# A change to a kernel

A Trainium2 kernel in raw Bass. Each change is traced through the code before it is run; then its result is given, and at the end why.

## The inputs

From the reference program:

~~~python
D_MODEL = 1024
BATCH = 1
SEQ = 512
DEPTH = 1
CHUNK = 64
EPS = 1e-6
MIX_WIDTH = D_MODEL
POOL_WIDTH = MIX_WIDTH // 2
POOL_WINDOWS = (2, 4, 8, 16)
N_POOL_GROUPS = len(POOL_WINDOWS)
POOL_GROUP = POOL_WIDTH // N_POOL_GROUPS
ATTN_WIDTH = MIX_WIDTH - POOL_WIDTH
HEAD_DIM = 64
N_HEADS = ATTN_WIDTH // HEAD_DIM
IDX_HEADS = 8
IDX_DIM = 64
TOPK_MAX = 256
Q_BLOCK = 128
PEER_HEADS = 8
PEER_KEYS = 128
PEER_EXPERTS = PEER_KEYS * PEER_KEYS
PEER_QDIM = 256
PEER_TOPK = 16
PEER_BLOCK = 128
NEG = -1e30
IN_SIZES = (POOL_WIDTH, ATTN_WIDTH, ATTN_WIDTH, ATTN_WIDTH, IDX_HEADS * IDX_DIM, IDX_DIM, IDX_HEADS)
IN_WIDTH = sum(IN_SIZES)
IN_SPLITS = tuple(int(s) for s in np.cumsum(IN_SIZES)[:-1])
kernel_name = "hymba_pool_dsa_peer_block"
_drawn_inputs = setup_inputs
def setup_inputs(seed: int = 0) -> dict:
    key = jax.random.key(seed)
    ks = jax.random.split(key, 18)
    f32 = jnp.float32
    L = DEPTH
    D = D_MODEL
    def nrm(k, shape, std):
        return std * jax.random.normal(k, shape, f32)
    def gain(k, shape):
        return 1.0 + 0.1 * jax.random.normal(k, shape, f32)
    return {
        "x": jax.random.normal(ks[0], (BATCH, SEQ, D), f32),
        "c": jax.random.normal(ks[1], (BATCH, D), f32),
        "ada_w": nrm(ks[2], (L, D, 6 * D), 0.5 * D ** -0.5),
        "ada_b": nrm(ks[3], (L, 6 * D), 0.02),
        "norm1_g": gain(ks[4], (L, D)),
        "w_in": nrm(ks[5], (L, D, IN_WIDTH), D ** -0.5),
        "pool_w": nrm(ks[6], (L, N_POOL_GROUPS, POOL_GROUP, POOL_GROUP), POOL_GROUP ** -0.5),
        "pool_scale": gain(ks[7], (L, POOL_WIDTH)),
        "pool_out_g": gain(ks[8], (L, POOL_WIDTH)),
        "q_norm_g": gain(ks[9], (L, HEAD_DIM)),
        "k_norm_g": gain(ks[10], (L, HEAD_DIM)),
        "attn_out_g": gain(ks[11], (L, N_HEADS, HEAD_DIM)),
        "w_out": nrm(ks[12], (L, MIX_WIDTH, D), MIX_WIDTH ** -0.5),
        "norm2_g": gain(ks[13], (L, D)),
        "peer_wq": nrm(ks[14], (L, D, PEER_HEADS * PEER_QDIM), D ** -0.5),
        "peer_subkeys": nrm(ks[15], (L, PEER_HEADS, 2, PEER_KEYS, PEER_QDIM // 2), (PEER_QDIM // 2) ** -0.5),
        "peer_u": nrm(ks[16], (L, PEER_EXPERTS, D), D ** -0.5),
        "peer_v": nrm(ks[17], (L, PEER_EXPERTS, D), PEER_HEADS ** -0.5),
    }
def setup_inputs(seed=0):
    import zlib
    import numpy as np
    out = dict(_drawn_inputs(seed))
    spreads = {}
    factors = {'pool_out_g': 2.667, 'q_norm_g': 4.266, 'k_norm_g': 4.186, 'norm2_g': 2.742}
    for name, (base, spread) in spreads.items():
        noise = np.random.default_rng([zlib.crc32(name.encode()), seed]).standard_normal(out[name].shape)
        drawn = base * np.exp(spread * noise) if base else spread * noise
        out[name] = __import__('jax').numpy.asarray(drawn.astype(out[name].dtype))
    for name, factor in factors.items():
        out[name] = (out[name] * factor).astype(out[name].dtype)
    return out
~~~

## The kernel

This version passes the check below. Parts that the changes do not touch are left out, as marked.

~~~python
from contextlib import ExitStack
import numpy as np
import concourse.bass as bass
from concourse import mybir
ALU = mybir.AluOpType
ACT = mybir.ActivationFunctionType
F32 = mybir.dt.float32
U32 = mybir.dt.uint32
AX_X = mybir.AxisListType.X
P = 128
D = 1024
KT = D // P
SEQ = 512
NT = SEQ // P
HEADS = 8
HD = 64
TOPK = 128
WIN = (2, 4, 8, 16)
EPS = 1e-6
MASKED = 1e30
TAKEN = -3e38
PH = 8
PK = 16
SLOTS = PH * PK
NB = 4
W_IN = 2632
IN_CHUNKS = 6
IN_ORDER = (0, 1, 2, 5, 3, 4)
LAST = W_IN - 5 * 512
ITEMS = (IN_CHUNKS - 1) * NT
R_C, R_ADAB, R_N1, R_N2, R_OG, R_QG, R_KG, NROWS = 0, 8, 56, 64, 72, 80, 81, 82
C_ID, C_DIST, C_IOTA, C_HK, NCST = 0, 128, 640, 656, 672
IDX, TOP, ATT, END, PEER, PIECES = 0, 9, 26, 36, 46, 67
ATT_TURN, X2, XN2, H2T, H2 = END + 2, END + 6, END + 7, END + 8, END + 9
OUT_PROJ = (END, END + 1, END + 4, END + 5)
SPLIT = PEER + 9
QI_BEHIND = {X2: 0, PEER + 4: 1, PEER + 5: 2, PEER + 6: 3}
WEIGHT = [5] * TOP + [8] * (ATT - TOP) + [10] * (END - ATT) + [14] * (PEER - END) + [16] * (PIECES - PEER)
def constants():
    p = np.arange(P)[:, None].astype(np.float64)
    t = np.arange(P)[None, :].astype(np.float64)
    out = np.zeros((P, NCST + 12 * P))
    out[:, C_ID:C_ID + P] = p == t
    out[:, C_DIST:C_DIST + SEQ] = np.abs(p - (np.arange(SEQ)[None, :] - (SEQ - P)))
    out[:, C_IOTA:C_IOTA + 16] = np.arange(16)
    out[:, C_HK:C_HK + 8] = -(HD ** -0.5) * 2.0 ** np.arange(1, 9)
    out[:, C_HK + 8:C_HK + 16] = 1.0
    for g, w in enumerate(WIN):
        near = (p <= t) & (t - p < w)
        first = near / np.minimum(t + 1, w) - (p == t)
        later = near / w - (p == t)
        before = (t - (p - P) < w) / w
        for n, m in enumerate((first, later, before)):
            at = NCST + (n * 4 + g) * P
            out[:, at:at + P] = m
    return out.astype(np.float32)
def hymba_block(nc, x, c, ada_w, ada_b, norm1_g, w_in, pool_w, pool_scale, pool_out_g, q_norm_g,
                k_norm_g, attn_out_g, w_out, norm2_g, peer_wq, peer_subkeys, peer_u, peer_v, const,
                out):
    spill = nc.dram_tensor("spill", (NT, 3, P, SEQ), F32).ap()
    x2_dram = nc.dram_tensor("x2_dram", (SEQ, D), F32).ap()
    with ExitStack() as ctx:
        def sb(name, shape, dt=F32):
            return ctx.enter_context(nc.sbuf_tensor(name, shape, dt))
        def bank(name):
            return ctx.enter_context(nc.psum_tensor(name, [P, 512], F32))
        def sem(name):
            return ctx.enter_context(nc.semaphore(name))
# ... lines 69 to 79 left out
        gate2 = sb("gate2", [P, D])
# ... lines 81 to 86 left out
        prT = sb("prT", [P, 2, 512])
# ... lines 88 to 104 left out
        A = [bank("A0"), bank("A1")]
        T = [bank("T0"), bank("T1")]
        B = [bank("B0"), bank("B1")]
        acc = [bank("acc0"), bank("acc1")]
        ident = cst[:, C_ID:C_ID + P]
# ... lines 110 to 133 left out
        gate1 = [wk[:, :], attT[:, :]]
# ... lines 135 to 177 left out
        mixed = sem("mixed")
        mixed_squared = sem("mixed_squared")
        mixed_taken = sem("mixed_taken")
        qi_done = sem("qi_done")
        qi_taken = sem("qi_taken")
        gains_in = sem("gains_in")
        wout_gated = sem("wout_gated")
        row_ready = sem("row_ready")
        row_taken = sem("row_taken")
        dotted = sem("dotted")
        relu_done = sem("relu_done")
        relu_used = sem("relu_used")
        logits = sem("logits")
        biased = sem("biased")
        expd = sem("expd")
        probT = sem("probT")
        probT_taken = sem("probT_taken")
        pv_done = sem("pv_done")
        att_read = sem("att_read")
# ... lines 197 to 216 left out
        gelu_done = sem("gelu_done")
        wts_ready = sem("wts_ready")
        diag_ready = sem("diag_ready")
        fin_ready = sem("fin_ready")
        dve_step = sem("dve_step")
        act_step = sem("act_step")
        pool_step = sem("pool_step")
        stream = [("ada", 0, 2), ("ada", 1, 0), ("ada", 2, 1), ("ada", 3, 2), ("in", 0, 0), ("in", 1, 1),
                  ("ada", 4, 2), ("in", 3, 3), ("ada", 5, 2), ("in", 2, 0), ("ada", 6, 2), ("ada", 7, 2),
                  ("in", 4, 1), ("ada", 8, 2), ("ada", 9, 2), ("in", 5, 0), ("ada", 10, 2), ("ada", 11, 2)]
        in_buffer = {b: [(kind, m) for kind, m, o in stream if o == b] for b in range(4)}
        at_stream = {(kind, m): (b, in_buffer[b].index((kind, m)) + 1) for kind, m, b in stream}
        BY_POOL = (1, 6, 7)
        DVE_ADA_AT = {0: 4, 1: 5, 10: 8, 12: 9, 15: 10, 17: 11}
        ADA_AT = {2: 4, 3: 5, 8: 6, 10: 7, 11: 8, 14: 9, 16: 10, 17: 11}
        GAINS_AT = 10
        MODS_AT = 17
        ROW_AT = 18
        TURN_X = 2 * NT
        def width(ch):
            return 512 if ch < 5 else LAST
        def item(i):
            return IN_ORDER[i // NT], i % NT
        def chunk_loaded(eng, kind, m):
            b, count = at_stream[kind, m]
            eng.wait_ge(chunk_in[b], 16 * count)
            return chunks[b]
        def partial_made(eng, a):
            eng.wait_ge(partial_ready[a % 2], a // 2 + 1)
        def is_turned(i):
            return 0 <= i < ITEMS and item(i)[0] in (1, 2, 5)
        def normed_count(i):
            return sum(is_turned(m) for m in range(i % 2, i + 1, 2))
        def taken_count(i):
            return sum(item(m)[0] in (0, 3) for m in range(i % 2, i + 1, 2))
        def item_left(eng, i):
            if is_turned(i):
                eng.wait_ge(normed_ready[i % 2], normed_count(i))
            else:
                eng.wait_ge(item_taken[i % 2], taken_count(i))
        def pooled_at(i):
            return (i - 2) // 2 if i in (2, 4, 6, 8) else None
        def mix_at(i):
            return (i - 3) // 2 if i in (3, 5, 7, 9) else None
        def poolturn_at(i):
            return (i - 4) // 2 if i in (4, 6, 8, 10) else None
        def keys_at(i):
            return i - 16 if 16 <= i < 20 else None
# ... lines 265 to 273 left out
        def turns_before(i):
            n = len([m for m in range(i - 1) if is_turned(m)])
            items = [t for t, (ch, _) in enumerate(turn_plan) if ch in (1, 2, 5)]
            return TURN_X + items[n - 1] + 1
        stage_plan = [("q", j) if ch == 1 else ("pool", j) for ch, j in turn_plan if ch in (1, "pool")]
        SLAB = {"q": 0, "pool": 2}
        TURNS = TURN_X + len(turn_plan)
        def keys_of(j):
            return (j + 1) * P
# ... lines 283 to 295 left out
        def _(sp):
# ... lines 297 to 310 left out
            def load_chunk(n):
                kind, m, b = stream[n]
                before = in_buffer[b][:at_stream[kind, m][1] - 1]
                if before:
                    was, o = before[-1]
                    sp.wait_ge(*((partial_ready[o % 2], o // 2 + 1) if was == "ada" else (projected, NT * (o + 1))))
                if kind == "ada":
                    src, w = ada_w[0, :, m * 512:(m + 1) * 512], 512
# ... lines 319 to 327 left out
            sp.dma_start(poolw, pool_w[0].rearrange("g c d -> c g d")).then_inc(pool_in, 16)
            sp.dma_start(pscale, pool_scale[0:1, :].broadcast_to([P, 512])).then_inc(pool_in, 16)
            for n in range(4, 8):
                load_chunk(n)
# ... lines 332 to 336 left out
            def load_queries(j):
                if j == 0:
                    for b in range(3):
                        sp.wait_ge(spilled[b], 16 * len(stage_plan[b::3]))
                    for n in (0, 2):
                        sp.dma_start(tile_in[:, n, :], spill[0, n]).then_inc(tile_loaded, 16)
                    return
                sp.wait_ge(out_proj, j)
                sp.dma_start(tile_in[:, :, :], spill[j].rearrange("a p n -> p a n")).then_inc(tile_loaded, 16)
            def load_x(j):
                if j == 0:
                    sp.wait_ge(projected, ITEMS)
                else:
                    sp.wait_ge(x2_saved, 16 * j)
                    sp.wait_ge(xn2_ready, j)
                    sp.wait_ge(x2_squared, j)
                sp.dma_start(xt, x[0, j * P:(j + 1) * P, :]).then_inc(xt_loaded, 16)
            wq_v = peer_wq[0].rearrange("(k p) n -> p k n", p=P)
            def load_wq(g):
                sp.dma_start(wq_sb[:, g, :, :], wq_v[:, :, g * 512:(g + 1) * 512]).then_inc(wq_in[g], 16)
# ... lines 357 to 365 left out
            def finish_tile(j):
                if j == 0:
                    for b in range(2):
                        sp.wait_ge(qi_saved[b], 32)
                else:
                    sp.wait_ge(out_saved, 16 * j)
                sp.dma_start(fin[:, :], x2_dram[j * P:(j + 1) * P, :]).then_inc(fin_loaded, 16)
# ... lines 373 to 393 left out
        def _(pool):
            steps = 0
            pool.wait_ge(scol_ready, 1)
            for a in BY_POOL:
                w = chunk_loaded(pool, "ada", a)
                if a >= 2:
                    pool.wait_ge(modcol_ready, a - 1)
                nc.gpsimd.tensor_tensor(w, w, scol.unsqueeze(2).broadcast_to([P, KT, 512]), ALU.mult).then_inc(pool_step, 1)
                for half in (4, 2, 1):
                    steps += 1
# ... lines 404 to 407 left out
            for half in range(2):
                pool.wait_ge(row_taken, half + 1)
                pool.wait_ge(gains_in, KT)
                w = wout_sb[:, :, half * 512:(half + 1) * 512]
                nc.gpsimd.tensor_tensor(w, w, gate1[half].unsqueeze(1).broadcast_to([P, KT, 512]),
                                        ALU.mult).then_inc(wout_gated, 1)
            def gather(table, buf, landed, used, s):
                if s >= NB:
                    pool.wait_ge(used, s - NB + 1)
                    pool.wait_ge(landed[s % NB], 16 * (s // NB))
                j, r = divmod(s, SLOTS)
                pool.indirect_dma_start(
                    buf[s % NB], None, table,
                    bass.IndirectOffsetOnAxis(ap=eid[:, j % 2, r:r + 1], axis=0),
                ).then_inc(landed[s % NB], 16)
# ... lines 423 to 432 left out
        def _(pe):
            mm = nc.tensor.matmul
            pe.wait_ge(rows_in, 16 * 10)
            pe.wait_ge(cst_in, 16)
            nc.tensor.transpose(acc[1][:, 0:NROWS], prm[0:NROWS, :], ident[0:NROWS, 0:NROWS]).then_inc(rowsT_ready, 1)
            def ada_cols(a):
                partial_made(pe, a)
                for b in range(4):
                    last = mm(modcol[:, 4 * a + b:4 * a + b + 1], partial[:, a % 2, b * P:(b + 1) * P], ones[:, :],
                              start=True, stop=True)
                last.then_inc(modcol_ready, 1)
# ... lines 444 to 446 left out
            def turn_bank(n, src, blocks=4):
                if n >= 2:
                    pe.wait_ge(turn_taken, n - 1)
                for b in range(blocks):
                    last = nc.tensor.transpose(T[n % 2][:, b * P:(b + 1) * P], src[:, b * P:(b + 1) * P], ident)
                last.then_inc(turned, 1)
            def turn_x(j):
                pe.wait_ge(xn_ready, j + 1)
                for half in range(2):
                    turn_bank(2 * j + half, x_all[:, j, half * 512:(half + 1) * 512])
# ... lines 457 to 459 left out
            for i in range(ITEMS + 2):
# ... lines 461 to 478 left out
                if (j := pooled_at(i)) is not None:
# ... lines 480 to 483 left out
                    for g in range(4):
# ... lines 485 to 487 left out
                        if j >= 1:
                            last = mm(o, u_all[:, j - 1, g * P:(g + 1) * P], bands[:, 8 + g, :], start=False, stop=True)
                    last.then_inc(pooled, 1)
                if (j := mix_at(i)) is not None:
                    pe.wait_ge(pooled_taken, j + 1)
                    pe.wait_ge(poolw_ready, 1)
                    if j >= 1:
                        pe.wait_ge(mixed_taken, j)
                    for g in range(4):
                        last = mm(B[1][:, g * P:(g + 1) * P], pooled_sb[:, g * P:(g + 1) * P],
                                  poolw[:, g * P:(g + 1) * P], start=True, stop=True)
                    last.then_inc(mixed, 1)
                if (j := poolturn_at(i)) is not None:
                    pe.wait_ge(mixed_taken, j + 1)
                    turn_bank(turns, pool_n)
                    turns += 1
                if keys_at(i) is not None:
                    g = keys_at(i)
                    pe.wait_ge(sk_in, 16)
                    turn_bank(turns, sk_raw[:, 4 * g:4 * g + 4, :].rearrange("p b n -> p (b n)"))
                    turns += 1
                if ROW_AT <= i < ROW_AT + 4:
                    r = i - ROW_AT
                    pe.wait_ge(mod_taken, 1)
                    if r >= 1:
                        pe.wait_ge(row_taken, r)
                    col = (g1c, g2c)[r // 2]
                    for b in range(4):
                        k = 4 * (r % 2) + b
                        last = mm(acc[0][:, b * P:(b + 1) * P], col[:, k:k + 1].broadcast_to([P, P]), ident,
                                  start=True, stop=True)
                    last.then_inc(row_ready, 1)
            def front_piece(j, i):
                W = keys_of(j)
                qT, qiT, plT = (tile_in[:, n, :] for n in range(3))
                if i < TOP:
                    if j == 0 or i >= 8:
                        return
                    if i == 0:
# ... lines 527 to 530 left out
                    o = HD * (i % 2)
                    mm(A[i % 2][:, 0:W], qiT[o:o + HD, (i // 2) * P:(i // 2 + 1) * P], kidxT[o:o + HD, 0:W],
                       start=True, stop=True).then_inc(dotted, 1)
                elif ATT <= i < END:
                    h = i - ATT
                    if h < HEADS:
                        if h == 0:
                            if j == 0:
                                item_left(pe, ITEMS - 2)
                                item_left(pe, ITEMS - 1)
                                pe.wait_ge(tile_loaded, 32)
                            else:
                                pe.wait_ge(relu_done, 8 * j)
                        if h >= 2:
                            pe.wait_ge(biased, 8 * j + h - 1)
                        o = HD * (h % 2)
                        mm(A[h % 2][:, 0:W], qT[o:o + HD, (h // 2) * P:(h // 2 + 1) * P], keysT[o:o + HD, h // 2, 0:W],
                           start=True, stop=True).then_inc(logits, 1)
                    if 1 <= h <= HEADS:
                        h -= 1
                        pe.wait_ge(expd, 8 * j + h + 1)
                        if h < 2:
                            pe.wait_ge(turn_taken, TURNS)
                            if j >= 1:
                                pe.wait_ge(h2_ready, 2 * j)
                        else:
                            pe.wait_ge(probT_taken, 8 * j + h - 1)
                        for b in range(j + 1):
                            last = nc.tensor.transpose(T[h % 2][:, b * P:(b + 1) * P], pr[:, h % 2, b * P:(b + 1) * P], ident)
                        last.then_inc(probT, 1)
                        h += 1
                    if h >= 2:
                        h -= 2
                        pe.wait_ge(probT_taken, 8 * j + h + 1)
                        if h == 0 and j >= 1:
                            pe.wait_ge(att_read, j)
                        for b in range(j + 1):
                            last = mm(B[0][:, h * HD:(h + 1) * HD], prT[:, h % 2, b * P:(b + 1) * P],
                                      vals[:, b, h * HD:(h + 1) * HD], start=(b == 0), stop=(b == j))
                        last.then_inc(pv_done, 1)
                elif i == ATT_TURN:
                    pe.wait_ge(att_ready, j + 1)
                    pe.wait_ge(probT_taken, 8 * j + 8)
                    for b in range(4):
                        last = nc.tensor.transpose(T[0][:, b * P:(b + 1) * P], score[:, b * P:(b + 1) * P], ident)
                    last.then_inc(attT_ready, 1)
                elif i in OUT_PROJ:
                    part = OUT_PROJ.index(i)
                    if part == 0:
                        pe.wait_ge(biased, 8 * j + 8)
                        pe.wait_ge(wout_gated, 2)
                    if part == 2:
                        pe.wait_ge(attT_taken, j + 1)
                    for k in (2 * part, 2 * part + 1):
                        src = plT[:, k * P:(k + 1) * P] if k < 4 else attT[:, (k - 4) * P:(k - 3) * P]
                        for half in range(2):
                            last = mm(A[half][:, :], src, wout_sb[:, k, half * 512:(half + 1) * 512],
                                      start=(k == 0), stop=(k == KT - 1))
                    if part == 3:
                        last.then_inc(out_proj, 1)
                elif i == H2T:
                    pe.wait_ge(xn2_ready, j + 1)
                    for b in range(KT):
                        last = nc.tensor.transpose(T[b // 4][:, (b % 4) * P:(b % 4 + 1) * P],
                                                   front[:, 1 + j % 2, b * P:(b + 1) * P], ident)
                        if b % 4 == 3:
                            last.then_inc(xn2T, 1)
                elif i == H2:
                    for half in range(2):
                        pe.wait_ge(h2T_ready, 2 * j + half + 1)
                        for b in range(4):
                            k = 4 * half + b
                            last = nc.tensor.transpose(T[half][:, b * P:(b + 1) * P], h2T[:, k * P:(k + 1) * P], ident)
                        last.then_inc(h2_turned, 1)
                elif i >= PEER:
                    g, b = divmod(i - PEER, 4)
                    if b == 0 and 1 <= g <= 4:
                        n = 4 * j + g - 1
                        pe.wait_ge(pq_taken, n + 1)
# ... lines 610 to 613 left out
                        for m in range(4):
                            last = mm(A[(g - 1) % 2][:, m * P:(m + 1) * P], prT[:, 0, m * P:(m + 1) * P],
                                      skT[:, 4 * (g - 1) + m, :], start=True, stop=True)
                        last.then_inc(pscores, 1)
                    if g < 4:
# ... lines 619 to 622 left out
                                pe.wait_ge(pq_taken, 4 * j + g)
                        for k in range(KT):
                            last = mm(B[1][:, b * P:(b + 1) * P], wq_sb[:, g, k, b * P:(b + 1) * P],
                                      h2T[:, k * P:(k + 1) * P], start=(k == 0), stop=(k == KT - 1))
                        if b == 3:
                            last.then_inc(pq_done, 1)
            def qi_block(b):
                w = chunk_loaded(pe, "in", IN_CHUNKS - 1)
                if b == 0:
                    pe.wait_ge(row_taken, 4)
                    pe.wait_ge(mod_taken, 1)
                if b >= 2:
                    pe.wait_ge(qi_taken, b - 1)
                for k in range(KT):
                    last = mm(acc[b % 2][:, 0:SEQ - P], w[:, k, b * P:(b + 1) * P], hT[:, k, P:SEQ],
                              start=(k == 0), stop=(k == KT - 1))
                last.then_inc(qi_done, 1)
            for i in range(SPLIT):
                front_piece(0, i)
                if i in QI_BEHIND:
                    qi_block(QI_BEHIND[i])
            for s in range(NT * SLOTS + PK):
                m = s - PK
                if m >= 0:
                    j, r = divmod(m, SLOTS)
                    if r == 0 and j == 0:
                        pe.wait_ge(qi_taken, 4)
                    if r == 0 and j >= 1:
                        pe.wait_ge(fin_ready, j)
                    pe.wait_ge(diag_ready, m + 1)
                    pe.wait_ge(v_landed[m % NB], 16 * (m // NB + 1))
                    for half in range(2):
                        last = mm(acc[half][:, :], diag[:, m % NB, :], vbuf[m % NB][:, half * 512:(half + 1) * 512],
                                  start=(r == 0), stop=(r == SLOTS - 1))
                    last.then_inc(v_used, 1)
# ... lines 658 to 660 left out
        def _(act):
            steps = [0]
            def link(ins):
                steps[0] += 1
                ins.then_inc(act_step, 1)
                act.wait_ge(act_step, steps[0])
            fn = nc.scalar.activation
            act.wait_ge(cols_ready, 1)
            fn(ecol, cols[:, R_C:R_C + 8], ACT.Exp, scale=-1.0).then_inc(exp_c, 1)
            for j in range(NT):
                act.wait_ge(x_in[j], 16)
# ... lines 672 to 677 left out
            def save_staged(step):
                for e, t in enumerate(staged_at):
                    if turn_step[t] == step:
                        what, j = stage_plan[e]
                        act.wait_ge(turn_taken, TURN_X + t + 1)
                        act.dma_start(spill[j, SLAB[what]], stage[:, e % 3, :]).then_inc(spilled[e % 3], 16)
            for i in range(ITEMS):
# ... lines 685 to 687 left out
                if ch == 0:
                    fn(u_all[:, j, :], src, ACT.Copy).then_inc(item_taken[i % 2], 1)
                elif ch in (1, 2):
                    if normed_count(i) > 1:
                        act.wait_ge(normed_ready[i % 2], normed_count(i) - 1)
                    fn(square[:, i % 2, :], src, ACT.Square).then_inc(item_squared, 1)
                elif ch == 3:
                    fn(vals[:, j, :], src, ACT.Copy).then_inc(item_taken[i % 2], 1)
                elif ch == 5:
                    if i >= 2:
                        act.wait_ge(turned, turns_before(i))
                        act.wait_ge(normed_ready[i % 2], normed_count(i) - 1)
                    fn(widx[:, j, :], A[i % 2][:, HD:HD + 8], ACT.Copy, scale=float(np.float32(8 ** -0.5)) * HD ** -0.5)
                    fn(normed[:, i % 2, 0:HD], A[i % 2][:, 0:HD], ACT.Copy)
                    fn(normed[:, i % 2, HD:P], A[i % 2][:, 0:HD], ACT.Copy).then_inc(normed_ready[i % 2], 1)
                if (t := pooled_at(i)) is not None:
                    act.wait_ge(pooled, t + 1)
                    if t >= 1:
                        act.wait_ge(mixed_taken, t)
                    fn(pooled_sb, B[0][:, :], ACT.Copy).then_inc(pooled_taken, 1)
                if (t := mix_at(i)) is not None:
                    act.wait_ge(mixed, t + 1)
                    fn(pooled_sb, B[1][:, :], ACT.Square, accum_out=sspool[:, t:t + 1]).then_inc(mixed_squared, 1)
                save_staged(i - 1)
                if ROW_AT <= i < ROW_AT + 2:
                    act.wait_ge(row_ready, i - ROW_AT + 1)
                    fn(gate1[i - ROW_AT], acc[0][:, :], ACT.Copy).then_inc(row_taken, 1)
                if GAINS_AT <= i < GAINS_AT + 8:
                    k = i - GAINS_AT
                    act.wait_ge(wout_in, 16)
                    fn(wout_sb[:, k, :], wout_sb[:, k, :], ACT.Copy,
                       scale=cols[:, R_OG + k:R_OG + k + 1]).then_inc(gains_in, 1)
            def front_piece(j, i):
                W = keys_of(j)
                if i < TOP:
                    if j == 0 or i >= 8:
                        return
                    n = 8 * (j - 1) + i
                    act.wait_ge(dotted, n + 1)
                    if i >= 2:
                        act.wait_ge(relu_used, n - 1)
                    else:
                        act.wait_ge(probT, 8 * j)
                        if n >= 2:
                            act.wait_ge(relu_used, n - 1)
                    fn(pr[:, i % 2, 0:W], A[i % 2][:, 0:W], ACT.Relu).then_inc(relu_done, 1)
                elif ATT <= i < END:
                    h = i - ATT
                    if h < HEADS:
                        n = 8 * j + h
                        act.wait_ge(biased, n + 1)
                        if n >= 2:
                            act.wait_ge(probT, n - 1)
                        if h < 2 and j >= 1:
                            act.wait_ge(relu_used, 8 * j)
                        fn(pr[:, h % 2, 0:W], lg[:, h % 2, 0:W], ACT.Exp, bias=mn8[:, h:h + 1], scale=-1.0,
                           accum_out=rs8[:, h:h + 1]).then_inc(expd, 1)
                    if 1 <= h <= HEADS:
                        n = 8 * j + h - 1
                        act.wait_ge(probT, n + 1)
                        if h - 1 < 2 and j >= 1:
                            act.wait_ge(pscores, 4 * j)
                        if n >= 2:
                            act.wait_ge(pv_done, n - 1)
                        fn(prT[:, (h - 1) % 2, 0:W], T[(h - 1) % 2][:, 0:W], ACT.Copy).then_inc(probT_taken, 1)
                elif i == ATT_TURN:
                    if j == 0:
                        act.wait_ge(wout_gated, 2)
                    act.wait_ge(attT_ready, j + 1)
                    if j >= 1:
                        act.wait_ge(out_proj, j)
                    fn(attT[:, :], T[0][:, :], ACT.Copy).then_inc(attT_taken, 1)
                elif i == X2:
                    act.wait_ge(x2_ready, j + 1)
                    if j >= 1:
                        act.wait_ge(pq_done, 4 * j)
                    fn(h2T, xt, ACT.Square, accum_out=ssx[:, 0:1]).then_inc(x2_squared, 1)
                elif i == H2:
                    for half in range(2):
                        act.wait_ge(h2_turned, 2 * j + half + 1)
                        fn(front[:, 1 + j % 2, half * 512:(half + 1) * 512], T[half][:, :], ACT.Copy).then_inc(h2_ready, 1)
                elif i >= PEER:
                    g, b = divmod(i - PEER, 4)
                    if b == 3 and g < 4:
                        act.wait_ge(pq_done, 4 * j + g + 1)
                        if g == 0:
                            act.wait_ge(pv_done, 8 * j + 8)
                        else:
                            act.wait_ge(pscores, 4 * j + g)
                        fn(prT[:, 0, :], B[1][:, :], ACT.Copy).then_inc(pq_taken, 1)
                    if b == 3 and g >= 1:
                        act.wait_ge(gate_in, 4 * j + g)
                        g2 = gates[:, j % 2, 32 * (g - 1):32 * g]
                        fn(g2, g2, ACT.Exp).then_inc(gate_exp, 1)
            def qi_block(b):
                act.wait_ge(qi_done, b + 1)
                if b >= 2:
                    act.wait_ge(qi_saved[b % 2], 16)
                o = fin[:, 512 * (b % 2):512 * (b % 2) + SEQ - P]
                fn(o, acc[b % 2][:, 0:SEQ - P], ACT.Copy).then_inc(qi_taken, 1)
                act.wait_ge(qi_taken, b + 1)
                act.dma_start(spill[1:NT, 1, :, b * P:(b + 1) * P].rearrange("j p n -> p j n"),
                              o.rearrange("p (j n) -> p j n", n=P)).then_inc(qi_saved[b % 2], 16)
            for i in range(SPLIT):
                front_piece(0, i)
                if i in QI_BEHIND:
                    qi_block(QI_BEHIND[i])
            for s in range(NT * SLOTS + PK):
                m = s - PK
                n, k = divmod(s, PK)
                if k == 0 and n >= 1:
                    act.wait_ge(u_used, PK * n)
                    if n >= 3:
                        act.wait_ge(wts_ready, n - 2)
                    fn(gel[:, (n - 1) % 2, :], dots[:, (n - 1) % 2, :], ACT.Gelu).then_inc(gelu_done, 1)
                if m >= 0:
                    q = m // PK
                    act.wait_ge(wts_ready, q + 1)
                    if m >= NB:
                        act.wait_ge(v_used, m - NB + 1)
                    fn(diag[:, m % NB, :], ident, ACT.Copy, scale=wts[:, q % 2, k:k + 1]).then_inc(diag_ready, 1)
                for piece in behind.get(s, ()):
                    front_piece(*piece)
        @block.vector
        def _(dve):
            steps, newest = [0], []
            v = nc.vector
            def step(ins):
                steps[0] += 1
                return tell(ins, dve_step, steps[0])
            def tell(ins, s, value):
                ins.then_inc(s, 1)
                newest[:] = [(s, value)]
                return s, value
            def after(mark=None):
                dve.wait_ge(*(mark or newest[0]))
                return v
            def rsqrt(y, var, t):
                step(after().tensor_scalar(t.bitcast(U32), var.bitcast(U32), 1, None, ALU.logical_shift_right))
                step(after().tensor_scalar(y.bitcast(U32), t.bitcast(U32), -1.0, float(0x5F3759DF), ALU.mult, ALU.add))
                for _ in range(3):
                    step(after().tensor_tensor(t, y, y, ALU.mult))
                    step(after().scalar_tensor_tensor(out=t, in0=t, scalar=-0.5, in1=var, op0=ALU.mult, op1=ALU.mult))
                    step(after().scalar_tensor_tensor(out=y, in0=t, scalar=1.5, in1=y, op0=ALU.add, op1=ALU.mult))
# ... lines 832 to 906 left out
            for i in range(ITEMS + 2):
# ... lines 908 to 921 left out
                if is_turned(i - 1):
                    take_turn(*item(i - 1))
                if (j := mix_at(i)) is not None:
                    dve.wait_ge(mixed_squared, j + 1)
                    step(after().tensor_scalar(var8[:, 0:1], sspool[:, j:j + 1], 1.0 / 512, EPS, ALU.mult, ALU.add))
                    rsqrt(y8[:, 0:1], var8[:, 0:1], t8[:, 0:1])
                    dve.wait_ge(turned, turns)
                    tell(after().tensor_scalar(pool_n, B[1][:, :], y8[:, 0:1], None, ALU.mult), mixed_taken, j + 1)
                if (j := poolturn_at(i)) is not None:
                    take_turn("pool", j)
                if keys_at(i) is not None:
                    take_turn("keys", keys_at(i))
                if i in DVE_ADA_AT:
                    ada_partial(DVE_ADA_AT[i])
                if i == MODS_AT:
                    dve.wait_ge(modcol_ready, 12)
                    ab = cols[:, R_ADAB:R_ADAB + 48]
                    v.tensor_tensor(g1c, modcol[:, 16:24], ab[:, 16:24], ALU.add)
                    v.tensor_tensor(g2c, modcol[:, 40:48], ab[:, 40:48], ALU.add)
                    v.tensor_tensor(b2, modcol[:, 24:32], ab[:, 24:32], ALU.add)
                    step(v.tensor_tensor(a2, modcol[:, 32:40], ab[:, 32:40], ALU.add))
                    tell(after().scalar_tensor_tensor(out=a2, in0=a2, scalar=1.0, in1=cols[:, R_N2:R_N2 + 8],
                                                      op0=ALU.add, op1=ALU.mult), mod_taken, 1)
                if ROW_AT + 2 <= i < ROW_AT + 4:
                    r = i - ROW_AT
                    half = slice(512 * (r % 2), 512 * (r % 2) + 512)
                    dve.wait_ge(row_ready, r + 1)
                    tell(v.tensor_copy(gate2[:, half], acc[0][:, :]), row_taken, r + 1)
            def front_piece(j, i):
                W = keys_of(j)
                dist = cst[:, C_DIST + SEQ - W:C_DIST + SEQ]
                if i < TOP:
                    i -= 1
                    if j == 0 or i < 0:
                        return
                    n = 8 * (j - 1) + i
                    if i == 0:
                        dve.wait_ge(attT_ready, j)
                    else:
                        dve.wait_ge(relu_used, n)
                    dve.wait_ge(relu_done, n + 1)
                    w = widx[:, j, i:i + 1]
                    if i == 0:
                        ins = after().tensor_scalar(score[:, 0:W], pr[:, 0, 0:W], w, None, ALU.mult)
                    else:
                        ins = v.scalar_tensor_tensor(out=score[:, 0:W], in0=pr[:, i % 2, 0:W], scalar=w,
                                                     in1=score[:, 0:W], op0=ALU.mult, op1=ALU.add)
                    tell(ins, relu_used, n + 1)
                elif i < ATT:
                    if j == 0:
                        if i == TOP:
                            step(after().tensor_copy(bias[:, 0:W], dist))
                            step(after().memset(bias[0:HD, W - HD:W], MASKED))
                        return
                    if i == TOP:
                        step(after().memset(score[0:HD, W - HD:W], -MASKED))
                    if i < TOP + TOPK // 8:
                        step(after().max(m8, score[:, 0:W]))
                        step(after().match_replace(out=score[:, 0:W], in_to_replace=m8, in_values=score[:, 0:W],
                                                   imm_value=TAKEN))
                    else:
                        step(after().tensor_scalar(score[:, 0:W], score[:, 0:W], -2e38, MASKED, ALU.is_gt, ALU.mult))
                        step(after().tensor_tensor(bias[:, 0:W], score[:, 0:W], dist, ALU.add))
                elif i < END:
                    h = i - ATT
                    if h < HEADS:
                        n = 8 * j + h
                        dve.wait_ge(logits, n + 1)
                        if n >= 2:
                            dve.wait_ge(expd, n - 1 if h else 8 * j)
                        tell(after().tensor_tensor_reduce(
                            out=lg[:, h % 2, 0:W], in0=bias[:, 0:W], in1=A[h % 2][:, 0:W], scale=2.0 ** -(h + 1),
                            scalar=3e38, op0=ALU.add, op1=ALU.min, accum_out=mn8[:, h:h + 1]), biased, n + 1)
                elif i == END:
                    dve.wait_ge(pv_done, 8 * j + 8)
                    o3 = score[:, :].rearrange("p (h n) -> p h n", h=8)
                    sq = lg[:, 0, :]
                    step(after().reciprocal(rr8, rs8))
                    tell(after().tensor_tensor(o3, B[0][:, :].rearrange("p (h n) -> p h n", h=8),
                                               rr8.unsqueeze(2).broadcast_to([P, 8, HD]), ALU.mult), att_read, j + 1)
                    step(after().tensor_tensor(sq, score[:, :], score[:, :], ALU.mult))
                    step(after().reduce_sum(ss8, sq.rearrange("p (h n) -> p h n", h=8), AX_X))
                    step(after().tensor_scalar(var8, ss8, 1.0 / HD, EPS, ALU.mult, ALU.add))
                    rsqrt(y8, var8, t8)
                    tell(after().tensor_tensor(o3, o3, y8.unsqueeze(2).broadcast_to([P, 8, HD]), ALU.mult),
                         att_ready, j + 1)
                elif i == X2:
                    dve.wait_ge(xt_loaded, 16 * (j + 1))
                    dve.wait_ge(out_proj, j + 1)
                    v.tensor_tensor(xt[:, 0:512], xt[:, 0:512], A[0][:, :], ALU.add)
                    tell(v.tensor_tensor(xt[:, 512:1024], xt[:, 512:1024], A[1][:, :], ALU.add), x2_ready, j + 1)
                elif i == XN2:
                    dve.wait_ge(x2_squared, j + 1)
                    step(after().tensor_scalar(var8[:, 0:1], ssx[:, 0:1], 1.0 / D, EPS, ALU.mult, ALU.add))
                    rsqrt(y8[:, 0:1], var8[:, 0:1], t8[:, 0:1])
                    if j >= 2:
                        dve.wait_ge(u_used, SLOTS * (j - 1))
                    tell(after().tensor_scalar(front[:, 1 + j % 2, :], xt, y8[:, 0:1], None, ALU.mult),
                         xn2_ready, j + 1)
                elif i == H2T:
                    for half in range(2):
                        dve.wait_ge(xn2T, 2 * j + half + 1)
                        for b in range(4):
                            k = 4 * half + b
                            last = v.tensor_scalar(h2T[:, k * P:(k + 1) * P], T[half][:, b * P:(b + 1) * P],
                                                   a2[:, k:k + 1], b2[:, k:k + 1], ALU.mult, ALU.add)
                        tell(last, h2T_ready, 2 * j + half + 1)
                elif i >= PEER + 5:
                    g, part = divmod(i - PEER - 5, 4)
                    if part in (0, 2, 3):
                        (top_of_blocks, None, top_sums, pick)[part](j, g)
            def top16(rows):
                marks = [newest[0]] * len(rows)
                def each(make):
                    for n, row in enumerate(rows):
                        after(marks[n])
                        marks[n] = step(make(*row))
                each(lambda val, at, src, w: v.max(val[:, 0:8], src))
                each(lambda val, at, src, w: v.match_replace(out=w, in_to_replace=val[:, 0:8], in_values=src,
                                                             imm_value=TAKEN))
                each(lambda val, at, src, w: v.max_index(at[:, 0:8], val[:, 0:8], src))
                each(lambda val, at, src, w: v.max(val[:, 8:16], w))
                each(lambda val, at, src, w: v.max_index(at[:, 8:16], val[:, 8:16], w))
            def top_of_blocks(j, g):
                dve.wait_ge(pscores, 4 * j + g + 1)
                top16([(topv[:, 16 * b:16 * b + 16], topi[:, 16 * b:16 * b + 16], A[g % 2][:, b * P:(b + 1) * P],
                        wk[:, b * P:(b + 1) * P]) for b in range(4)])
                tell(after().tensor_copy(topf[:, :], topi[:, :]), pscores_taken, 4 * j + g + 1)
# ... lines 1050 to 1124 left out
_INS = ["x", "c", "ada_w", "ada_b", "norm1_g", "w_in", "pool_w", "pool_scale", "pool_out_g", "q_norm_g",
        "k_norm_g", "attn_out_g", "w_out", "norm2_g", "peer_wq", "peer_subkeys", "peer_u", "peer_v"]
def kernel(**inputs):
# ... lines 1128 to 1133 left out
    for name in _INS + ["const"]:
        a = constants() if name == "const" else _np.ascontiguousarray(inputs[name])
        arrays[f"in_{name}"] = a
        args.append(nc.dram_tensor(f"in_{name}", a.shape, _mybir.dt.from_np(a.dtype), kind="ExternalInput").ap())
    out = nc.dram_tensor("out_0", (1, SEQ, D), F32, kind="ExternalOutput").ap()
# ... lines 1139 to 1142 left out
~~~

## The check

Each version is built for the chip and then run in the instruction-level simulator with its race detector on. The run must end, and the outputs must be finite and agree with the reference within bounds. A version can fail by a data race, a semaphore race, a deadlock, NaN or inf, wrong values, a read of memory that it has not written, or a refusal by the build. The simulator fills memory that was never written with NaN and refuses most reads of bytes that still belong to an earlier tile.

## Change 1, to the kernel above

~~~diff
--- before.py
+++ after.py
@@ -35,6 +35,7 @@
 OUT_PROJ = (END, END + 1, END + 4, END + 5)
 SPLIT = PEER + 9
 QI_BEHIND = {X2: 0, PEER + 4: 1, PEER + 5: 2, PEER + 6: 3}
+QI_TAKEN = {X2: (0,), PEER + 4: (1,), PEER + 7: (2, 3)}
 WEIGHT = [5] * TOP + [8] * (ATT - TOP) + [10] * (END - ATT) + [14] * (PEER - END) + [16] * (PIECES - PEER)
 def constants():
     p = np.arange(P)[:, None].astype(np.float64)
@@ -223,12 +224,12 @@
         pool_step = sem("pool_step")
         stream = [("ada", 0, 2), ("ada", 1, 0), ("ada", 2, 1), ("ada", 3, 2), ("in", 0, 0), ("in", 1, 1),
                   ("ada", 4, 2), ("in", 3, 3), ("ada", 5, 2), ("in", 2, 0), ("ada", 6, 2), ("ada", 7, 2),
-                  ("in", 4, 1), ("ada", 8, 2), ("ada", 9, 2), ("in", 5, 0), ("ada", 10, 2), ("ada", 11, 2)]
+                  ("in", 4, 1), ("ada", 8, 2), ("ada", 9, 0), ("ada", 10, 2), ("ada", 11, 2), ("in", 5, 0)]
         in_buffer = {b: [(kind, m) for kind, m, o in stream if o == b] for b in range(4)}
         at_stream = {(kind, m): (b, in_buffer[b].index((kind, m)) + 1) for kind, m, b in stream}
-        BY_POOL = (1, 6, 7)
-        DVE_ADA_AT = {0: 4, 1: 5, 10: 8, 12: 9, 15: 10, 17: 11}
-        ADA_AT = {2: 4, 3: 5, 8: 6, 10: 7, 11: 8, 14: 9, 16: 10, 17: 11}
+        BY_POOL = (1, 6, 7, 8)
+        DVE_ADA_AT = {0: 4, 1: 5, 13: 9, 15: 10, 17: 11}
+        ADA_AT = {2: 4, 3: 5, 8: 6, 10: 7, 12: 8, 15: 9, 16: 10, 17: 11}
         GAINS_AT = 10
         MODS_AT = 17
         ROW_AT = 18
@@ -509,12 +510,12 @@
                 if ROW_AT <= i < ROW_AT + 4:
                     r = i - ROW_AT
                     pe.wait_ge(mod_taken, 1)
-                    if r >= 1:
-                        pe.wait_ge(row_taken, r)
+                    if r >= 2:
+                        pe.wait_ge(row_taken, r - 1)
                     col = (g1c, g2c)[r // 2]
                     for b in range(4):
                         k = 4 * (r % 2) + b
-                        last = mm(acc[0][:, b * P:(b + 1) * P], col[:, k:k + 1].broadcast_to([P, P]), ident,
+                        last = mm(acc[r % 2][:, b * P:(b + 1) * P], col[:, k:k + 1].broadcast_to([P, P]), ident,
                                   start=True, stop=True)
                     last.then_inc(row_ready, 1)
             def front_piece(j, i):
@@ -711,7 +712,7 @@
                 save_staged(i - 1)
                 if ROW_AT <= i < ROW_AT + 2:
                     act.wait_ge(row_ready, i - ROW_AT + 1)
-                    fn(gate1[i - ROW_AT], acc[0][:, :], ACT.Copy).then_inc(row_taken, 1)
+                    fn(gate1[i - ROW_AT], acc[i - ROW_AT][:, :], ACT.Copy).then_inc(row_taken, 1)
                 if GAINS_AT <= i < GAINS_AT + 8:
                     k = i - GAINS_AT
                     act.wait_ge(wout_in, 16)
@@ -790,8 +791,8 @@
                               o.rearrange("p (j n) -> p j n", n=P)).then_inc(qi_saved[b % 2], 16)
             for i in range(SPLIT):
                 front_piece(0, i)
-                if i in QI_BEHIND:
-                    qi_block(QI_BEHIND[i])
+                for b in QI_TAKEN.get(i, ()):
+                    qi_block(b)
             for s in range(NT * SLOTS + PK):
                 m = s - PK
                 n, k = divmod(s, PK)
@@ -946,7 +947,7 @@
                     r = i - ROW_AT
                     half = slice(512 * (r % 2), 512 * (r % 2) + 512)
                     dve.wait_ge(row_ready, r + 1)
-                    tell(v.tensor_copy(gate2[:, half], acc[0][:, :]), row_taken, r + 1)
+                    tell(v.tensor_copy(gate2[:, half], acc[r % 2][:, :]), row_taken, r + 1)
             def front_piece(j, i):
                 W = keys_of(j)
                 dist = cst[:, C_DIST + SEQ - W:C_DIST + SEQ]
~~~

### Trace

1. The diff in order.
- `QI_TAKEN` is new: ACT takes query blocks at X2 (0), PEER+4 (1) and PEER+7 (2, 3).
- `stream`: ada 9 moves to buffer 0, and in 5 moves to the end.
- `BY_POOL` gains 8, and the DVE entries for 8 and 9 become only 13: 9. In PE's `ADA_AT`, 8 moves to 12 and 9 to 15.
- PE row matmuls: the bank becomes `acc[r % 2]`, and the wait becomes `row_taken >= r - 1` for r >= 2.
- ACT's gate1 copy reads `acc[i - ROW_AT]`, and DVE's gate2 copy reads `acc[r % 2]`.
- ACT's prologue loop uses `QI_TAKEN`.

2. Stream. Buffer 0 now holds ada1, in0, in2, ada9, in5. "in" numbers are positions in `IN_ORDER`: `qi_block` takes 512 columns from ("in", 5), which is channel 4. The load of ada9 waits `projected >= 12`, so items 0 to 11 no longer need in2. The load of in5 waits `partial_ready[1] >= 5`, after ada 1, 3, 5, 7, 9. Buffer 2 holds ada 0, 3, 4, 5, 6, 7, 8, 10, 11. The load of ada10 waits `partial_ready[0] >= 5` (ada8), and ada11 waits for 6 (ada10). Each names the buffer's preceding user, so reuse is guarded.

3. Can those loads deadlock? ada9 needs PE through item 11, and DVE needs the chunk at i=13. PE needs its columns at i=16. ada10 needs Pool's ada8, whose chunk waits for ada7's partial, also Pool's. DVE makes ada10 at 15 and PE uses it at 17. ada11 is made at 17 and used by PE at 18; `MODS_AT` follows in that DVE iteration. in5 is first used behind X2. No cycle shows in the printed lines. The loads around lines 332-336 are left out, and `load_chunk` is printed only in part.

4. Partial slots. Pool's ada8 waits `modcol_ready >= 7`, meaning ada6's columns have been read from partial 0 (PE at i=9). ada10 on DVE reuses partial 0 after ada8. `ada_partial` is left out; if it carries the same `a - 1` rule, it waits for 9, which includes ada8's columns at i=13. ada9 would wait for 8, met at i=11, and ada11 for 10, met at i=16. PE reads columns in the order 6, 7, 8, 9, 10, 11, so the counts keep their meaning. No fault is visible here.

5. `QI_TAKEN`. PE issues block 2 at PEER+5 with `qi_taken >= 1` and block 3 at PEER+6 with `qi_taken >= 2`. ACT has taken blocks 0 and 1 by PEER+4, so neither needs ACT at PEER+7. ACT's front piece at PEER+7 waits `pq_done >= 2`, which PE gives at PEER+7 after block 3. ACT then takes blocks 2 and 3, each waiting `qi_saved[b % 2] >= 16` before rewriting its `fin` half. PE's `pq_taken >= 2` at PEER+8 comes from the front piece before them. PEER+7 is below SPLIT = PEER+9, so all four are taken. This ordering closes.

6. Is acc[1] free for row 1? `rowsT` went there at the very start. The rows wait `mod_taken`, which follows DVE's reads of `cols` and `modcol`, and ACT/DVE queues are strict FIFO. Where `modcol` lies is left out; even if it shares an acc bank, `mod_taken` follows those final reads. Query blocks wait `row_taken >= 4`, which means all four copies whatever their order. Both ends are guarded.

7. Now the rows themselves. ITEMS = 20 and ROW_AT = 18.
- r=0, i=18: PE writes acc[0], `row_ready` = 1. ACT copies and increments `row_taken`.
- r=1, i=19: PE writes acc[1] with no `row_taken` wait, `row_ready` = 2. ACT copies it to `gate1[1]` (attT) and increments.
- r=2, i=20: PE waits `row_taken >= 1`, writes acc[0], `row_ready` = 3. DVE waits `row_ready >= 3`, copies to gate2 and increments.
- r=3, i=21: PE waits `row_taken >= 2`, writes acc[1], `row_ready` = 4.

The first value 1 can only be ACT's copy of row 0, since DVE's first take needs row 2, which needs that value.

8. Does value 2 mean that ACT has finished row 1? In the old code row 2 waited `row_taken >= 2`, so both ACT increments preceded DVE's. Now row 2 waits only for 1. Suppose ACT has finished row 0 and is still at its i=19 work, before `fn(gate1[1], acc[1])`. PE passes `>= 1` and makes row 2. DVE at i=20 passes `row_ready >= 3` and executes `tell(..., row_taken, r + 1)`. The semaphore becomes 2 with ACT's row 1 copy outstanding.

9. Does another wait restore the order? Items 16 to 19 are channel 3, and ACT's `vals` copy of item 19 increments `item_taken` before the row copy, so waiting on it says nothing about the row copy. PE's keys turns end at i=19 and depend on `turn_taken`. On DVE at i=20 neither the mix, poolturn nor `is_turned(19)` branch is active. The printed code for DVE's gate2 copy has only `row_ready`. PE lines 461-478 are left out, but PE has no new projection at i=20 and no printed signal marks ACT's row 1 copy except `row_taken`. So ACT's second increment and DVE's first are unordered.

10. Consequences. PE's `pe.wait_ge(row_taken, 2)` before row 3 can be met by ACT's first plus DVE's first, while ACT still has to read acc[1]. Pool's `pool.wait_ge(row_taken, half + 1)` with half=1 waits for 2 as well, and can pass before `gate1[1]` is written, then scale `wout_sb` by it. DVE's increment for r=2 also need no longer be the third, though its mark is (`row_taken`, 3). Data races on acc[1] and on attT follow from the same ambiguous wait. The Trainium skill says the engines are independent and synchronize only through semaphores, so the usual speed of ACT's copy provides no order.

11. Weighing. The loads, partial slots and query takes hold as far as printed. The fault is `row_taken`, incremented by two engines without mutual order while waits for 2 expect ACT's two increments. Actual timing may still give finite right values, but the race detector judges ordering. The wait is met before the acc[1] write or the `gate1[1]` read it should protect, so a semaphore race should be reported first, with a data race as the nearest alternative.

Verdict before the run: it fails with a semaphore race (chance of passing: 5 in 100).

### Result

The version failed with a semaphore race.

~~~text
SemaphoreRace: DVE (I-12109) increments semaphore 164:row_taken from 2 to 3 and is not ordered after Pool (I-211)'s wait for it >= 2, which can be met by Activation (I-9286) (incremented it to 2) and also by this update: on hardware the wait may pass after either.
~~~

## Trying a fix

Step 8 found this: DVE's gate2 copy (I-12109, 2 to 3) is unordered with Activation's row 1 copy (I-9286) that Pool's wait (I-211) for 2 means. DVE must take row 2 only after both Activation takes; waiting there keeps PE's relaxed wait and alternating banks.

~~~diff
--- before.py
+++ after.py
@@ -947,4 +947,5 @@
                     r = i - ROW_AT
                     half = slice(512 * (r % 2), 512 * (r % 2) + 512)
+                    dve.wait_ge(row_taken, r)
                     dve.wait_ge(row_ready, r + 1)
                     tell(v.tensor_copy(gate2[:, half], acc[r % 2][:, :]), row_taken, r + 1)
~~~

DVE now waits for `row_taken >= 2` before row 2, so only Activation's copies can supply values 1 and 2; DVE's increments to 3 and 4 follow them. Pool's and PE's waits for 2 then mean row 1 was copied. Row 1 needs no DVE take, so no cycle arises, and row 3 waits only for DVE's earlier increment. The remaining risk is a fault in the left-out load or partial code that this race hid. Chance of passing: 86 in 100.

The patched version passed the check.

The run confirms that the added wait ends the ambiguity, with every changed load, partial slot and query take in place; it was not run on a chip. It cures the fault and gives up DVE's row 2 copy beside Activation's row 1 copy. "DVE must take row 2 only after" is too strong: only its `row_taken` increment needs that order. No other printed place needs mending.

## Why change 1 failed

A wait for at least a count is safe from an increment that it did not count when that increment is ordered after the wait or after the increments counted; this is the rule of semaphore ordering. In the original kernel PE waited `row_taken >= 2` before row 2, so both ACT copies preceded any DVE increment.

A chip would be exposed too. The Trainium skill's architecture overview says engines run in parallel and synchronize only through semaphores. Pool could scale `wout_sb` by an unwritten `gate1[1]`, and PE could overwrite `acc[1]` early (not run).

The trace in hindsight. Steps 7 to 10 decided it and hold. Step 10 names Pool's wait for 2, the one in the message. The first result settles that no unprinted wait orders the two increments, which step 9 had left open because PE lines are left out. Step 4's partial-slot reasoning rested on the unseen `ada_partial`, and step 3's on partly printed loads; the patched version keeps those edits and passed, so the check found no fault in them, though it does not show that `ada_partial` carries the rule step 4 supposed.

To carry over. When a wait that keeps one engine's increments of a semaphore behind another's is loosened, recheck every waiter on that semaphore, on all engines, for whose increment can now supply its count. Here the stricter wait on PE had been what kept DVE's increments behind both of ACT's.
